# A change to a kernel

A Trainium2 kernel in raw Bass. Each change is traced through the code before it is run; then its result is given, and at the end why.

## The inputs

From the reference program:

~~~python
D_MODEL = 1024
BATCH = 1
SEQ = 256
DEPTH = 1
CTX_LEN = 256
GRID_W = 64
A_HEADS = 4
A_DK = 128
A_DV = 128
A_KW = A_HEADS * A_DK
A_VW = A_HEADS * A_DV
A_CHUNK = 64
B_GROUPS = 4
B_GW = 128
B_W = B_GROUPS * B_GW
B_CHUNK = 2 * GRID_W
D_FF = -(-8 * D_MODEL // (3 * 256)) * 256
N_MOD = 6
EPS = 1e-6
CTX_STATE_COLS = 2 * A_KW + A_VW
SPLIT_IDX = (A_KW, 2 * A_KW, 2 * A_KW + A_VW, 3 * A_KW + A_VW, 3 * A_KW + 2 * A_VW,
             3 * A_KW + 2 * A_VW + B_W, 3 * A_KW + 2 * A_VW + 2 * B_W,
             3 * A_KW + 2 * A_VW + 2 * B_W + D_MODEL)
IN_COLS = 3 * A_KW + 2 * A_VW + 2 * B_W + 2 * D_MODEL
DEPTH_2 = 2
N_MIXERS = 2
N_SB_LAYERS = (DEPTH_2 + 1) // 2
N_MLA_LAYERS = DEPTH_2 // 2
Q_BLOCK = 128
SB_HEADS = 16
SB_HEAD_DIM = D_MODEL // SB_HEADS
MLA_HEADS = 16
MLA_Q_LORA = 256
MLA_KV_LORA = 128
MLA_NOPE_DIM = 64
MLA_ROPE_DIM = 32
MLA_V_DIM = 64
ROPE_THETA = 10000.0
D_FF_2 = 2816
FFN_RESIDUAL_WEIGHT = 0.5
N_NORMS_PER_LAYER = 6
def setup_inputs(seed=0):
    out = dict(first_inputs(seed))
    for name, value in second_inputs(seed + 1).items():
        if name != "x":
            out[name + "_2"] = value
    return out
def setup_inputs(seed=0):
    import zlib
    import numpy as np
    out = dict(_drawn_inputs(seed))
    spreads = {}
    factors = {'ctx': 4.762,
     'c_ctx': 6.229,
     'b_mod': 3.159,
     'g_norm_a': 2.827,
     'ln_v_g': 5.714,
     'ln_v_b': 36.357,
     'b_s': 3.184,
     'mla_q_norm_2': 3.235}
    for name, (base, spread) in spreads.items():
        noise = np.random.default_rng([zlib.crc32(name.encode()), seed]).standard_normal(out[name].shape)
        drawn = base * np.exp(spread * noise) if base else spread * noise
        out[name] = __import__('jax').numpy.asarray(drawn.astype(out[name].dtype))
    for name, factor in factors.items():
        out[name] = (out[name] * factor).astype(out[name].dtype)
    return out
~~~

## The kernel

This version passes the check below. Parts that the changes do not touch are left out, as marked.

~~~python
from contextlib import ExitStack
import concourse.bass as bass
from concourse import mybir
F32 = mybir.dt.float32
F32R = mybir.dt.float32r
I32 = mybir.dt.int32
ALU = mybir.AluOpType
ACT = mybir.ActivationFunctionType
AX = mybir.AxisListType.X
P = 128
T = 256
D = 1024
KD = D // P
FT = 22
# ... lines 15 to 21 stand in the diff
MW = 448
PARTS = {"up": 4, "sbv": 4, "mla": 4, "mod": 1, "down": 1, "wo": 1, "sbo": 1, "mlao": 1}
C_ID, C_ONE, C_TRI, C_NEG, C_INV, C_SGN, C_SEL, C_END = 0, 128, 256, 384, 512, 513, 514, 516
S_CC, S_BMOD, S_GMIX, S_GFFN, S_GFIN, S_GNA, S_LBG, S_NG2, S_QN, S_KVN, S_END = (
    0, 16, 64, 72, 80, 88, 89, 105, 201, 203, 204)
def weight_plan():
    plan = [("win", i, 1024) for i in (0, 2, 1, *range(3, 20))]
    nxt = 8
    for i in range(10, 22):
        n = 2 if i < 14 else 1
        plan += [("mod", nxt + z, 2048) for z in range(n)]
        nxt += n
        plan += [("win", 2 * i + z, 1024) for z in range(2)]
    plan += [("wpa", i, 1024) for i in range(4)] + [("wpb", i, 1024) for i in range(4)]
    plan += [("wo", i, 1024) for i in range(8)]
    for v in range(7):
        if v == 2:
            plan += [("sbv", i, 1024) for i in range(8)]
            plan += [("sbqk", i, 1024) for i in range(16)]
            plan += [("sbo", i, 1024) for i in range(8)]
        elif v == 5:
            plan += [("mla", i, 2 * MW) for i in range(4)]
            plan += [("mlakv", i, 1024) for i in range(2)]
            plan += [("mlaq", i, 1024) for i in range(4)]
            plan += [("mlao", i, 1024) for i in range(8)]
        else:
            plan += [("up", UP * FFN[v] + i, 1024) for i in range(UP)]
            plan += [("down", FT * FFN[v] + i, 1024) for i in range(FT)]
    return plan
class Values:
    def __init__(self):
        self.value, self.count, self.sems, self.known = {}, {}, {}, False
    def sig(self, kind, *of):
        n = self.count[kind] = self.count.get(kind, 0) + 1
        assert self.value.setdefault((kind, *of), n) == n, (kind, of)
        return (self.sems.get(kind), 1)
    def at(self, kind, *of):
        return (self.sems[kind], self.value[kind, *of]) if self.known else (None, 0)
    def kinds(self):
        kinds = list(self.count)
        self.count, self.known = {}, True
        return kinds
class Ring:
    def __init__(self, tiles):
        self.tiles, self.place = tiles, {}
        self.restart()
    def restart(self):
        self.i, self.free, self.held = 0, {}, set()
    def take(self, name, free):
        n = len(self.tiles)
        while self.i % n in self.held:
            self.i += 1
        z, self.i = self.i % n, self.i + 1
        before = self.free.get(z)
        self.place[name], self.free[z] = z, free
        return self.tiles[z], before
    def hold(self, name):
        self.held.add(self.place[name])
    def release(self, name):
        self.held.remove(self.place[name])
    def of(self, name):
        return self.tiles[self.place.get(name, 0)]
class Pass:
    def op(self, *args, **more):
        return self
    matmul = transpose = activation = tensor_tensor = tensor_scalar = scalar_tensor_tensor = op
    tensor_copy = tensor_reduce = tensor_tensor_scan = reciprocal = memset = bn_stats = bn_aggr = op
    stream_shuffle = affine_select = preload_act_table_set = dma_start = then_inc = wait_ge = op
class Port:
    def __init__(self, eng):
# ... lines 92 to 96 left out
def build(nc, a, out):
# ... lines 98 to 100 left out
    with ctx:
# ... lines 102 to 144 left out
        BANK = Ring([ctx.enter_context(nc.psum_tensor(f"PS{i}", [P, 512], F32)) for i in range(8)])
# ... lines 146 to 206 left out
        GH = ph("GH", 16, [P, FT, T], F32R)
        GL = ph("GL", 38, [P, FT, T], F32R)
        VT = ph("VT", 16, [P, 2, 1024])
        OH = ph("OH", 24, [P, 8, T], F32R)
        OL = ph("OL", 32, [P, 8, T], F32R)
# ... lines 212 to 286 left out
        def block_end(b, h):
            name = {0: ("wo",), 3: ("sbo_",), 6: ("mlao_",)}.get(b, ("dn", b - 1))
            return [(*name, h, n) for n in range(2)], at(*name, FT - 1 if name[0] == "dn" else KD - 1, h)
        def pe_program(pe, e):
# ... lines 291 to 404 left out
            for c in range(2):
                BANK.hold(("fg", 0, c))
# ... lines 407 to 415 left out
            for c in range(2):
                BANK.release(("fg", 0, c))
# ... lines 418 to 592 left out
                        m.then_inc(*sig("gt", v, j, h))
                    yield
            def wide(name, kind, i, h, free, lh, ll, first, last):
                w, wl, split = weights(kind, i)
                pe.wait_ge(*split)
                if first:
                    for n in range(2):
                        o_, empty = bank((*name, h, n), free(n))
                        pe.wait_ge(*empty)
                b2 = [BANK.of((*name, h, n)) for n in range(2)]
                for z, (l, r) in enumerate(((lh, w), (lh, wl), (ll, w))):
                    for n in range(2):
                        m = e.matmul(b2[n][:, :], l, r[:, n * 512:(n + 1) * 512], start=(first and z == 0),
                                     stop=(last and z == 2), skip_group_check=True)
                return m
            def narrow(name, kind, i, h, free, first, last, between=None, n=512):
                w, wl, split = weights(kind, i)
                pe.wait_ge(*split)
                if first:
                    o_, empty = bank(name, free)
                    pe.wait_ge(*empty)
                o_ = BANK.of(name)
                for y in range(2):
                    k = 2 * (i % 4) + y
                    l, ll = XH[:, k, h * P:(h + 1) * P], XL[:, k, h * P:(h + 1) * P]
                    s = slice(y * n, (y + 1) * n)
                    e.matmul(o_[:, 0:n], l, w[:, s], start=(k == 0), stop=False, skip_group_check=True)
                    e.matmul(o_[:, 0:n], l, wl[:, s], start=False, stop=False, skip_group_check=True)
                    m = e.matmul(o_[:, 0:n], ll, w[:, s], start=False, stop=(k == KD - 1), skip_group_check=True)
                    if between and not y:
                        next(between)
                return m
            def lagged(n, step, came, left):
                for p in range(n + LAG):
                    if p < n:
                        step(p, 0)
                    if came is not None and p == LAG - 1:
                        turn(came, 1, 0)
                        turn(came, 1, 1)
                    if p >= LAG:
                        step(p - LAG, 1)
                    if left is not None and p >= n + LAG - 2:
                        turn(left, 0, p - n - LAG + 2)
            def out_step(name, kind, xh, xl, low, free):
                def step(p, h):
                    pe.wait_ge(*low(p, h))
                    m = wide((name,), kind, p, h, lambda n: free(h, n), xh[:, p, h * P:(h + 1) * P],
                             xl[:, p, h * P:(h + 1) * P], p == 0, p == KD - 1)
                    if h or p == KD - 1:
                        m.then_inc(*sig(name, p, h))
                        used[chunk[kind, p]] = (name, p, h)
                return step
            def ffn(v):
                def step(p, h):
                    between = None
                    if p >= 7 and p % 4 == 3 and p <= UP + 3:
                        between = turn_gated(v, p // 4 - 1, h)
                        next(between)
                    if p < UP:
                        j, c = p // 4, p % 4
                        pe.wait_ge(*at("xl", v, h, c // 2))
                        m = narrow(("up", v, j, h), "up", UP * FFN[v] + p, h, ("gg", v, j, h), c == 0, c == 3, between)
                        if h or c == 3:
                            m.then_inc(*sig("up", v, p, h))
                        used[chunk["up", UP * FFN[v] + p]] = ("up", v, p, 1)
                    else:
                        d = p - UP
                        pe.wait_ge(*at("gl", v, d // 2, h))
                        m = wide(("dn", v), "down", FT * FFN[v] + d, h,
                                 lambda n: ("y", v + 1, h, n) if v == 0 else ("x", v + 1, h, 0),
                                 GH[:, d, h * P:(h + 1) * P], GL[:, d, h * P:(h + 1) * P], d == 0, d == FT - 1)
                        if between:
                            next(between)
                        if h or d == FT - 1:
                            m.then_inc(*sig("dn", v, d, h))
                        used[chunk["down", FT * FFN[v] + d]] = ("dn", v, d, 1)
                lagged(UP + FT, step, v, v + 1 if v < 6 else None)
            lagged(KD, out_step("wo", "wo", MH, ML, lambda p, h: at("ml", p // 2), lambda h, n: ("y", 0, h, n)), None, 0)
            ffn(0)
            ffn(1)
            def sv_step(p, h):
                n, c = p // 4, p % 4
                pe.wait_ge(*at("xl", 2, h, c // 2))
                m = narrow(("sv", n, h), "sbv", p, h, ("svc", n, h), c == 0, c == 3)
                if h or c == 3:
                    m.then_inc(*sig("sv", p, h))
                used[chunk["sbv", p]] = ("sv", p, 1)
            lagged(KD, sv_step, 2, None)
            def rows_spread(b):
                o_, empty = bank(("rk", b), ("rkc", b))
                pe.wait_ge(*at("rr", b, 1, "x"))
                pe.wait_ge(*empty)
                turned_rows(o_, RP[:, b, :], 0, 2).then_inc(*sig("rk", b))
            def sb_back(h):
                p0 = 64 * (h % 2)
                if h % 2 == 0:
                    b, empty = bank(("sbo", h // 2), ("ol", 2, h // 2))
                    pe.wait_ge(*empty)
                b, aw = BANK.of(("sbo", h // 2)), AW.of(("aw", h))
                pe.wait_ge(*at("awm", h, 1))
                pe.wait_ge(*at("svc", 1, 1))
                v = lambda t: VT[:, t, h * 64:h * 64 + 64]
                e.matmul(b[p0:p0 + 64, 0:256], v(0), aw[:, 0:256], start=True, stop=False, skip_group_check=True)
                e.matmul(b[p0:p0 + 64, 128:256], v(1), aw[:, 256:384], start=False, stop=True,
                         skip_group_check=True).then_inc(*sig("sbo", h))
            def sb_mid(h):
                b, sp = BANK.of(("sbs", h)), SPB.of(("sp_", h))
                pe.wait_ge(*at("spm", h, 1))
                pe.wait_ge(*at("dve", "nu"))
                e.matmul(b[:, 0:256], NU[:, 0, :], sp[:, 0:256], start=False, stop=False, skip_group_check=True)
                e.matmul(b[:, 128:256], NU[:, 1, :], sp[:, 256:384], start=False, stop=False, skip_group_check=True)
                e.matmul(b[:, 256:384], NU[:, 0, :], sp[:, 256:384], start=False, stop=True,
                         skip_group_check=True).then_inc(*sig("sbm", h))
            def sb_scores(h):
                p0, qk = 64 * (h % 2), QK.of(("qk", h // 2))
                b, empty = bank(("sbs", h), ("aw", h))
                kT = lambda t: qk[p0:p0 + 64, 1, t * P:(t + 1) * P]
                pe.wait_ge(*at("qk", h // 2, 1))
                pe.wait_ge(*empty)
                e.matmul(b[:, 0:256], kT(0), qk[p0:p0 + 64, 0, :], start=True, stop=False, skip_group_check=True)
                e.matmul(b[:, 256:384], kT(1), qk[p0:p0 + 64, 0, P:T], start=False, stop=False,
                         skip_group_check=True).then_inc(*sig("sbs", h))
            sbo_step = out_step("sbo_", "sbo", OH, OL, lambda p, h: at("ol", 2, p), lambda h, n: ("x", 3, h, 0))
            for pr in range(10):
                if pr < 8:
                    pair("sbqk", pr, ("sqk", pr), ("qk", pr, 1), XH, XL, at("xl", 2, 1, 1))
                if pr == 0:
                    rows_spread(2)
                if pr == 8:
                    for k in range(6):
                        sbo_step(k, 0)
                if pr >= 2:
                    sb_back(2 * pr - 4)
# ... lines 726 to 732 stand in the diff
                    sb_mid(2 * pr - 1)
# ... lines 734 to 740 stand in the diff
            ffn(3)
            ffn(4)
            o_, empty = bank(("ktab",), ("act", "ktab"))
            pe.wait_ge(*at("dve", "tab"))
            pe.wait_ge(*empty)
            for t in range(2):
                m = e.transpose(o_[:, t * P:(t + 1) * P], TAB[:, 0, t * P:(t + 1) * P], IDN)
            m.then_inc(*sig("pe", "ktab"))
            def mla_step(p, h):
                pe.wait_ge(*at("xl", 5, h, p // 2))
                m = narrow(("mp", h), "mla", p, h, ("cn", h, 3), p == 0, p == 3, n=MW)
                if h or p == 3:
                    m.then_inc(*sig("mp", p, h))
                used[chunk["mla", p]] = ("mp", p, 1)
            def latents_turned(h):
                o_, empty = bank(("ct", h), ("kr", h))
                pe.wait_ge(*at("cn", h, 3))
                pe.wait_ge(*empty)
                for y in range(4):
                    m = e.transpose(o_[:, y * P:(y + 1) * P], CN[:, h, y * P:(y + 1) * P], IDN)
                m.then_inc(*sig("ct", h))
            def keys(h, z):
                w, wl, split = weights("mlakv", 0)
                o_, empty = bank(("kk", h, z), ("kf", h, z, 1))
                pe.wait_ge(*split)
                pe.wait_ge(*at("cl", h))
                pe.wait_ge(*empty)
                hs = slice(h * P, (h + 1) * P)
                for y in range(4):
                    c = slice((4 * z + y) * P, (4 * z + y + 1) * P)
                    m = three(o_[:, y * P:(y + 1) * P], w[:, c], wl[:, c], CH[:, 2, hs], CL[:, 2, hs], True, True)
                m.then_inc(*sig("kk", h, z))
                used[chunk["mlakv", 0]] = ("kk", h, z)
            def values(h):
                w, wl, split = weights("mlakv", 1)
                hs = slice(h * P, (h + 1) * P)
                pe.wait_ge(*split)
                pe.wait_ge(*at("cl", h))
                for n in range(2):
                    o_, empty = bank(("vl", h, n), ("dve" if n else "act", "vl", h))
                    c = slice(n * 512, (n + 1) * 512)
                    pe.wait_ge(*empty)
                    three(o_[:, :], CH[:, 2, hs], CL[:, 2, hs], w[:, c], wl[:, c], True,
                          True).then_inc(*sig("vl", h, n))
                used[chunk["mlakv", 1]] = ("vl", h, 1)
            def queries(x):
                o_, empty = bank(("mq", x), ("qf", x))
                pe.wait_ge(*at("cl", 1))
                pe.wait_ge(*empty)
                for y in range(2):
                    c = slice((2 * x + y) % 8 * P, (2 * x + y) % 8 * P + P)
                    for k in range(2):
                        w, wl, split = weights("mlaq", x // 4 * 2 + k)
                        pe.wait_ge(*split)
                        m = three(o_[:, y * T:(y + 1) * T], w[:, c], wl[:, c], CH[:, k, :], CL[:, k, :], k == 0, k == 1)
                m.then_inc(*sig("mq", x))
                used[chunk["mlaq", x // 4 * 2]] = used[chunk["mlaq", x // 4 * 2 + 1]] = ("mq", x)
            def scores(h, i):
                o_, empty = bank(("ms", h, i), ("ex", h, i, 1 if h else 3))
                pe.wait_ge(*at("qf", i if h else 2 * i + 1))
                pe.wait_ge(*at("kf", h, i // (4 if h else 2), 1))
                pe.wait_ge(*at("kr_", i // 2 if h else i))
                pe.wait_ge(*at("dve", "tab"))
                pe.wait_ge(*empty)
                for y in range(2 if h else 4):
                    x, n = (2 * i + y, T) if h else (4 * i + y, P)
                    e.matmul(o_[:, y * n:(y + 1) * n], QF[:, x, h * P:(h + 1) * P], KF[:, x, 0:n], start=(y == 0),
                             stop=False, skip_group_check=True)
                if h:
                    masked = o_[:, :].rearrange("p (a b c) -> p a b c", a=2, b=2)[:, :, 1, :]
                else:
                    masked = four(o_[:, :])
                e.matmul(masked, IDNR[:, :], NEGR[:, :].unsqueeze(1).to_broadcast([P, 2 if h else 4, P]), start=False,
                         stop=True, skip_group_check=True).then_inc(*sig("ms", h, i))
            def weights_turned(h, i):
                o_, empty = bank(("mt", h, i), ("pt", h, i))
                px = PX.of(("px", h, i))
                pe.wait_ge(*at("ex", h, i, 1 if h else 3))
                pe.wait_ge(*empty)
                for y in range(4):
                    m = e.transpose(o_[:, y * P:(y + 1) * P], px[:, y * P:(y + 1) * P], IDN)
                m.then_inc(*sig("mt", h, i))
            def mixed(h, i):
                g = i // 2 if h else i
                if h == 0 or i % 2 == 0:
                    o_, empty = bank(("mo", h, g), ("ot", h, g))
                    pe.wait_ge(*empty)
                o_, pt = BANK.of(("mo", h, g)), PT.of(("pt", h, i))
                pe.wait_ge(*at("pt", h, i))
                pe.wait_ge(*at("act", "vl", h))
                pe.wait_ge(*at("dve", "vl", h))
                first = h == 0 or i % 2 == 0
                for y in range(2 if h else 4):
                    x = 2 * i + y if h else 4 * i + y
                    for t in range(h + 1):
                        m = e.matmul(o_[:, x % 4 * 65:x % 4 * 65 + 65], pt[:, (y * (h + 1) + t) * P:(y * (h + 1) + t + 1) * P],
                                     VA[:, t, x * 65:x * 65 + 65], start=(first and y == 0 and t == 0), stop=(t == h),
                                     skip_group_check=True)
                m.then_inc(*sig("mo", h, i))
            def mixed_turned(h, z):
                o_, empty = bank(("ott", h, z), ("ol", 5, h, z))
                pe.wait_ge(*at("ot", h, 2 * z + 1))
                pe.wait_ge(*empty)
                for y in range(4):
                    m = e.transpose(o_[:, y * P:(y + 1) * P], OT[:, h, (4 * z + y) * P:(4 * z + y + 1) * P], IDN)
                m.then_inc(*sig("ott", h, z))
            for p in range(8):
                if p < 4:
                    mla_step(p, 0)
                if p == 3:
                    turn(5, 1, 0)
                    turn(5, 1, 1)
                if p == 6:
                    latents_turned(0)
                if p >= 4:
# ... lines 856 to 863 stand in the diff
            values(1)
            queries(1)
            queries(2)
            queries(3)
            scores(0, 0)
            queries(4)
            queries(5)
            scores(0, 1)
            weights_turned(0, 0)
            queries(6)
            queries(7)
            scores(0, 2)
            mixed(0, 0)
            weights_turned(0, 1)
            scores(0, 3)
            scores(1, 0)
            mixed(0, 1)
            weights_turned(0, 2)
            scores(1, 1)
            mixed_turned(0, 0)
            mixed(0, 2)
            weights_turned(0, 3)
            weights_turned(1, 0)
            scores(1, 2)
            mlao_step = out_step("mlao_", "mlao", MOH, MOL, lambda p, h: at("ol", 5, h, p // 4),
                                 lambda h, n: ("x", 6, h, 0))
            mixed(0, 3)
            mixed(1, 0)
            weights_turned(1, 1)
            scores(1, 3)
            for i in range(2, 9):
                if i == 3:
                    mixed_turned(0, 1)
                if i == 6:
                    mixed_turned(1, 0)
                mlao_step(i - 2, 0)
                if i == 2:
                    BANK.hold(("mlao_", 0, 0))
                    BANK.hold(("mlao_", 0, 1))
                mixed(1, i - 1)
                if i < 8:
                    weights_turned(1, i)
                if i < 6:
                    scores(1, i + 2)
            mlao_step(7, 0)
            BANK.release(("mlao_", 0, 0))
            BANK.release(("mlao_", 0, 1))
            for k in range(8):
                if k == 1:
                    mixed_turned(1, 1)
                mlao_step(k, 1)
                if 4 <= k <= 5:
                    turn(6, 0, k - 4)
            ffn(6)
        def act_program(ac, e):
            cursor = [0]
            def split(last):
                while cursor[0] <= min(last, len(plan) - 1):
                    j = cursor[0]
                    if plan[j][0] == "mod":
                        cursor[0] += 1
                        continue
                    s, c = slot[j], plan[j][2]
                    ac.wait_ge(s_raw[s], 16 * (j // SLOTS + 1))
                    e.activation(WH[s][:, 0:c], RAW[s][:, 0:c], ACT.Copy).then_inc(*sig("hi", j))
                    cursor[0] += 1
            def split_to(kind, i):
                split(chunk[kind, i if kind == "mod" else 2 * i + 1] + 5)
            def rows_in(n):
                e.dma_start(GROW[n % 2][:, :], a["grow"][n:n + 1, :].to_broadcast([P, D])).then_inc(s_grow[n % 2], 16)
# ... lines 934 to 1143 left out
                                 accum_out=sta[:, n:n + 1]).then_inc(*sig("sq", b, h, n))
            def root(b, h):
                sta = STA[:, 2 * b + h, :]
                ac.wait_ge(*(at("sq", b, h, 1) if b < 2 else at("rr", b, h, "sum")))
                s = sta[:, 0:1] if b < 2 else sta[:, 2:3]
                half = b in HALVED
                e.activation(sta[:, 3:4], s, ACT.Sqrt, bias=EPS4 if half else EPSV,
                             scale=(4.0 if half else 1.0) / D).then_inc(*sig("rq", b, h))
            def turned(b, h, z):
                ac.wait_ge(*at("tn", b, h, z))
                e.activation(XH[:, 4 * z:4 * z + 4, h * P:(h + 1) * P], four(TN.of(("tn", b, h, z))[:, :]),
                             ACT.Copy).then_inc(*sig("xh", b, h, z))
            def scale_of_input(b, h):
                sta = STA[:, 2 * b + h, :]
                ac.wait_ge(*at("x", b, h, 1))
                e.activation(JUNK[:, :], X[:, h, :], ACT.Square, accum_out=sta[:, 5:6]).then_inc(*sig("sq", b, h, "x"))
                ac.wait_ge(*at("sq", b, h, "x"))
                e.activation(sta[:, 6:7], sta[:, 5:6], ACT.Sqrt, bias=EPSV, scale=1.0 / D).then_inc(*sig("rq", b, h, "x"))
            def boundary(b, c0, between=None):
                if b < 2:
                    split(c0 + 3)
                square_of(b, 0, 0)
                if b == 6:
                    between()
                square_of(b, 0, 1)
                root(b, 0)
                if b == 6:
                    split(c0 + 2)
                    turned(b, 0, 0)
                    turned(b, 0, 1)
                    split(c0 + 4)
                elif b < 7:
                    split(c0 + 4)
                    turned(b, 0, 0)
                square_of(b, 1, 0)
                if b < 6:
                    turned(b, 0, 1)
                square_of(b, 1, 1)
                root(b, 1)
                if b < 7:
                    split(c0 + 6)
                    if b:
                        scale_of_input(b, 0)
                    turned(b, 1, 0)
                    turned(b, 1, 1)
                    if b == 5:
                        between()
                    if b:
                        scale_of_input(b, 1)
                ac.wait_ge(*at("x", b, 1, 1))
                for n in {0: (2,), 1: (3, 4)}.get(b, (b + 3,)):
                    if n < 9:
                        rows_in(n)
            def gate(v, j, h):
                sl, before = SL.take(("sl", v, j, h), ("gg", v, j, h))
                ac.wait_ge(*at("up", v, 4 * j + 3, h))
                ac.wait_ge(*after(before))
                g = BANK.of(("up", v, j, h))[:, 0:T]
                if v:
                    ac.wait_ge(*at("rr", v, h, "x"))
                    m = e.activation(sl[:, :], g, ACT.Silu, scale=RP[:, v, h:h + 1])
                else:
                    m = e.activation(sl[:, :], g, ACT.Silu)
                m.then_inc(*sig("sl", v, j, h))
            def gated(v, j, h):
                ac.wait_ge(*at("gt", v, j, h))
                e.activation(GH[:, 2 * j:2 * j + 2, h * P:(h + 1) * P], two(BANK.of(("gt", v, j, h))[:, 0:T]),
                             ACT.Copy).then_inc(*sig("gh", v, j, h))
            def ffn(v):
                e.preload_act_table_set("silu_and_others")
# ... lines 1214 to 1222 stand in the diff
                        gated(v, j - 1, 0)
                    if z == 3 and j < FT // 2:
                        gate(v, j, 0)
                    if p == UP + 7:
                        if v == 3:
                            angles()
                        e.preload_act_table_set("sqrt_and_others")
            def angles():
                ac.wait_ge(*at("dve", "ang", 7))
                e.activation(SIN[:, :], ANG[:, :], ACT.Sin).then_inc(*sig("act", "sin"))
                e.activation(NN[:, :], ANG[:, :], ACT.Abs).then_inc(*sig("act", "abs"))
                ac.wait_ge(*at("act", "abs"))
                e.activation(COS[:, :], NN[:, :], ACT.Sin, bias=PIV, scale=-1.0).then_inc(*sig("act", "cos"))
                e.activation(IDNR[:, :], IDN, ACT.Copy)
                e.activation(NEGR[:, :], NEGM, ACT.Copy).then_inc(*sig("act", "mask"))
            e.preload_act_table_set("sqrt_and_others")
            for p in range(KD):
                split(chunk["wo", 0] + p + AHEAD)
            boundary(0, chunk["up", 0])
            ffn(0)
            boundary(1, chunk["up", UP])
            ffn(1)
            boundary(2, chunk["sbv", 0])
            def values_kept(n, h):
                ac.wait_ge(*at("sv", 4 * n + 3, h))
                ac.wait_ge(*at("rr", 2, h, "x"))
                e.activation(VT[:, h, n * 512:(n + 1) * 512], BANK.of(("sv", n, h))[:, :], ACT.Copy,
                             scale=RP[:, 2, h:h + 1]).then_inc(*sig("svc", n, h))
            def rows_kept_of(b, dst):
                ac.wait_ge(*at("rk", b))
                e.activation(dst[:, :], BANK.of(("rk", b))[:, 0:T], ACT.Copy).then_inc(*sig("rkc", b))
            e.preload_act_table_set("natural_log_exp_and_others")
            for p in range(KD):
                split(chunk["sbv", 0] + p + AHEAD)
                if p == 3:
                    values_kept(0, 0)
            values_kept(0, 1)
            values_kept(1, 0)
            split(chunk["sbqk", 0] + 4)
            values_kept(1, 1)
            rows_kept_of(2, RK)
            def heads_out(pr, done):
                ac.wait_ge(*done)
                e.activation(OH[:, pr, :], BANK.of(("sbo", pr))[:, 0:T],
                             ACT.Copy).then_inc(*sig("oh", 2, pr))
            for pr in range(10):
                if 1 <= pr <= 8:
                    hs = (2 * pr - 2, 2 * pr - 1)
                    for h in hs:
                        ab, before = AB.take(("ab", h), ("ln", h))
                        ac.wait_ge(*at("sbs", h))
                        ac.wait_ge(*after(before))
                        e.activation(ab[:, :], BANK.of(("sbs", h))[:, 0:384], ACT.Abs).then_inc(*sig("ab", h, 0))
                    for h in hs:
                        ab = AB.of(("ab", h))
                        ac.wait_ge(*at("ab", h, 0))
                        e.activation(ab[:, :], ab[:, :], ACT.Exp, scale=-1.0).then_inc(*sig("ab", h, 1))
                    for h in hs:
                        ln, before = LNB.take(("ln", h), ("sp_", h))
                        ac.wait_ge(*at("ab", h, 1))
                        ac.wait_ge(*after(before))
                        e.activation(ln[:, :], AB.of(("ab", h))[:, :], ACT.Ln, bias=ONE[:, 0:1]).then_inc(*sig("ln", h))
                if pr >= 2:
                    heads_out(pr - 2, at("sbo", 2 * pr - 3))
                if 1 <= pr <= 8:
                    for h in hs:
                        aw, before = AW.take(("aw", h), ("sbo", h))
                        ac.wait_ge(*at("sbm", h))
                        ac.wait_ge(*after(before))
                        e.activation(aw[:, :], BANK.of(("sbs", h))[:, 0:384], ACT.Exp).then_inc(*sig("aw", h))
                split(chunk["sbqk", 0] + min(2 * pr + max(5, min(pr + 2, 9)), 26))
            e.preload_act_table_set("sqrt_and_others")
            boundary(3, chunk["up", UP * FFN[3]])
            e.dma_start(POS[:, :], a["pos"].to_broadcast([P, T])).then_inc(s_pos, 16)
            ffn(3)
            boundary(4, chunk["up", UP * FFN[4]])
# ... lines 1299 to 1308 left out
            def latents_turned(h):
                hs = slice(h * P, (h + 1) * P)
                ac.wait_ge(*at("cg", h))
                e.activation(KR[:, hs], BANK.of(("ct", h))[:, 384:512], ACT.Copy, scale=MSC).then_inc(*sig("kr", h))
                e.activation(CH[:, :, hs], TN.of(("cg", h))[:, 0:384].rearrange("p (a b) -> p a b", a=3),
                             ACT.Copy).then_inc(*sig("ch", h))
# ... lines 1315 to 1361 left out
            latents_turned(0)
# ... lines 1363 to 1365 left out
            latents_turned(1)
# ... lines 1367 to 1405 left out
            split(chunk["up", UP * FFN[6] + 1])
            boundary(6, chunk["up", UP * FFN[6]], lambda: mixed_turned(1, 1))
            ffn(6)
            boundary(7, None)
        def dve_program(dv, e):
# ... lines 1411 to 1835 left out
                added(b, 0)
                if b < 2:
                    split(c0 + 3)
                sum_of(b, 0)
                inverse(b, 0)
                renewed(b, 0, 0)
                renewed(b, 0, 1)
                if b == 6:
                    split(c0 + 2)
                    scaled(b, 0, 0)
                    turned(b, 0, 0)
                    scaled(b, 0, 1)
                    turned(b, 0, 1)
                    split(c0 + 3)
                elif b < 7:
                    split(c0 + 3)
                    scaled(b, 0, 0)
                    turned(b, 0, 0)
                    scaled(b, 0, 1)
                updates(b, 1)
                if b < 6:
                    turned(b, 0, 1)
                added(b, 1)
                sum_of(b, 1)
                if b < 7:
                    split(c0 + 4)
                inverse(b, 1)
                renewed(b, 1, 0)
                renewed(b, 1, 1)
                if b < 7:
                    if b < 2:
                        scaled(b, 1, 0)
                        split(c0 + 5)
                        turned(b, 1, 0)
                        if b:
                            scale_of_input(b, 0)
                        scaled(b, 1, 1)
                        turned(b, 1, 1)
                    else:
                        split(c0 + 5)
                        scale_of_input(b, 0)
                        if b == 5:
                            scale_of_latents(0)
                        scaled(b, 1, 0)
                        scaled(b, 1, 1)
                        turned(b, 1, 0)
                        turned(b, 1, 1)
                    if b == 5:
                        between()
                    split(c0 + 6)
                    if b:
                        scale_of_input(b, 1)
            def gate(v, j, h):
                gg, before = GG.take(("gg", v, j, h), ("gt", v, j, h))
                dv.wait_ge(*at("sl", v, j, h))
                dv.wait_ge(*after(before))
                u, sl = BANK.of(("up", v, j, h))[:, T:2 * T], SL.of(("sl", v, j, h))
                if v:
                    m = e.scalar_tensor_tensor(gg[:, :], u, RP[:, v, h:h + 1], sl[:, :], ALU.mult, ALU.mult)
                else:
                    m = e.tensor_tensor(gg[:, :], u, sl[:, :], ALU.mult)
                m.then_inc(*sig("gg", v, j, h))
            def gated(v, j, h):
                hs = slice(h * P, (h + 1) * P)
                dv.wait_ge(*at("gh", v, j, h))
                e.tensor_tensor(GL[:, 2 * j:2 * j + 2, hs], two(BANK.of(("gt", v, j, h))[:, 0:T]),
                                GH[:, 2 * j:2 * j + 2, hs].bitcast(F32), ALU.subtract).then_inc(*sig("gl", v, j, h))
            def ffn(v):
                c0 = chunk["up", UP * FFN[v]]
                for p in range(UP + FT):
# ... lines 1906 to 1916 stand in the diff
                        angles()
            def angles():
                dv.wait_ge(s_pos, 16)
                e.tensor_copy(ANG[:, :], POS[:, :]).then_inc(*sig("dve", "ang", 0))
                dv.wait_ge(*at("dve", "ang", 0))
                e.tensor_scalar(ANG[:, :], ANG[:, :], CST[:, C_INV:C_INV + 1], None, ALU.mult).then_inc(*sig("dve", "ang", 1))
                dv.wait_ge(*at("dve", "ang", 1))
                e.tensor_scalar(NN[:, :], ANG[:, :], 0.15915494309189535, 12582912.0, ALU.mult,
                                ALU.add).then_inc(*sig("dve", "ang", 2))
                dv.wait_ge(*at("dve", "ang", 2))
                e.tensor_scalar(NM[:, :], NN[:, :], 12582912.0, None, ALU.subtract).then_inc(*sig("dve", "ang", 3))
                for z, c in enumerate((6.28125, 0.0019340515136718750, 1.2556659146e-06)):
                    dv.wait_ge(*at("dve", "ang", 3 + z))
                    e.scalar_tensor_tensor(ANG[:, :], NM[:, :], -c, ANG[:, :], ALU.mult,
                                           ALU.add).then_inc(*sig("dve", "ang", 4 + z))
                dv.wait_ge(*at("dve", "ang", 6))
                e.tensor_scalar(ANG[:, :], ANG[:, :], 3.1415925, -3.1415925, ALU.min, ALU.max).then_inc(*sig("dve", "ang", 7))
                dv.wait_ge(*at("act", "sin"))
                dv.wait_ge(*at("act", "mask"))
                for z, p0 in enumerate((64, 0)):
                    r = slice(p0 + 32, p0 + 64)
                    e.memset(TAB[64 - p0:128 - p0, z, :], 1.0)
                    e.tensor_copy(TAB[p0:p0 + 32, z, :], COS[p0:p0 + 32, :])
                    m = e.tensor_scalar(TAB[r, z, :], SIN[r, :], CST[r, C_SGN:C_SGN + 1], None, ALU.mult)
                m.then_inc(*sig("dve", "tab"))
            for p in range(KD):
                split(chunk["wo", 0] + p + AHEAD)
            boundary(0, chunk["up", 0])
            ffn(0)
            boundary(1, chunk["up", UP])
            ffn(1)
            boundary(2, chunk["sbv", 0])
            dv.wait_ge(*at("dn", 1, FT - 1, 1))
            e.tensor_scalar(NU[:, 0, :], TRI, -1.0, None, ALU.mult)
            e.tensor_scalar(NU[:, 1, :], ONE, -1.0, None, ALU.mult).then_inc(*sig("dve", "nu"))
            for p in range(KD):
                split(chunk["sbv", 0] + p + AHEAD)
            split(chunk["sbqk", 0] + 4)
            def heads_out(pr):
                dv.wait_ge(*at("oh", 2, pr))
                e.tensor_tensor(OL[:, pr, :], BANK.of(("sbo", pr))[:, 0:T],
                                OH[:, pr, :].bitcast(F32), ALU.subtract).then_inc(*sig("ol", 2, pr))
            for pr in range(10):
                if 1 <= pr <= 8:
                    for h in (2 * pr - 2, 2 * pr - 1):
                        sp, before = SPB.take(("sp_", h), ("sbm", h))
                        dv.wait_ge(*at("ln", h))
                        dv.wait_ge(*after(before))
                        e.scalar_tensor_tensor(sp[:, :], BANK.of(("sbs", h))[:, 0:384], 0.0, LNB.of(("ln", h))[:, :],
                                               ALU.max, ALU.add).then_inc(*sig("sp_", h))
                if pr >= 2:
                    heads_out(pr - 2)
                if pr < 8:
                    qk, before = QK.take(("qk", pr), ("sbs", 2 * pr + 1))
                    b, rb = BANK.of(("sqk", pr)), RK
                    dv.wait_ge(*at("sqk", pr))
                    dv.wait_ge(*at("rkc", 2))
                    dv.wait_ge(*after(before))
                    e.scalar_tensor_tensor(qk[:, 0, :], b[:, 0:T], 0.125, rb[:, :], ALU.mult,
                                           ALU.mult).then_inc(*sig("qk", pr, 0))
                    e.tensor_tensor(qk[:, 1, :], b[:, T:2 * T], rb[:, :], ALU.mult).then_inc(*sig("qk", pr, 1))
                split(chunk["sbqk", 0] + min(2 * pr + max(5, min(pr + 2, 9)), 26))
            boundary(3, chunk["up", UP * FFN[3]])
            ffn(3)
            boundary(4, chunk["up", UP * FFN[4]])
            ffn(4)
            def latents(h):
                b, nrm, rp = BANK.of(("mp", h)), NRM[:, h, :], RP[:, 5, h:h + 1]
                dv.wait_ge(*at("lrq", h))
                e.reciprocal(nrm[:, 6:8], nrm[:, 4:6]).then_inc(*sig("lat", h, "inverse"))
# ... lines 1987 to 2087 left out
            split(chunk["up", UP * FFN[6] + 1])
            boundary(6, chunk["up", UP * FFN[6]], lambda: mixed_turned(1, 1))
# ... lines 2090 to 2150 left out
def kernel(**inputs):
# ... lines 2152 to 2166 left out
    def gated(w):
        return cols(w.reshape(D, 2, FT // 2, 2 * P).transpose(0, 2, 1, 3).reshape(D, 2 * FT * P), 4 * P)
# ... lines 2169 to 2197 left out
    up = [g["w_up"][0]] + list(g["ffn_w_in_2"].reshape(4, D, 2 * FT * P))
    down = [g["w_down"][0]] + list(g["ffn_w_out_2"].reshape(4, FT * P, D))
# ... lines 2200 to 2238 left out
~~~

## The check

Each version is built for the chip and then run in the instruction-level simulator with its race detector on. The run must end, and the outputs must be finite and agree with the reference within bounds. A version can fail by a data race, a semaphore race, a deadlock, NaN or inf, wrong values, a read of memory that it has not written, or a refusal by the build. The simulator fills memory that was never written with NaN and refuses most reads of bytes that still belong to an earlier tile.

## Change 1, to the kernel above

~~~diff
--- before.py
+++ after.py
@@ -15,7 +15,7 @@
 EPS = 1e-6
 SLOTS = 10
 AHEAD = 3
-LAG = 4
+LAG = 5
 UP = 44
 FFN = {0: 0, 1: 1, 3: 2, 4: 3, 6: 4}
 NEG = -1e30
@@ -726,7 +726,8 @@
                     sb_back(2 * pr - 3)
                 if pr >= 8:
                     sbo_step(2 * pr - 16, 1)
-                    sbo_step(2 * pr - 15, 1)
+                    if pr == 8:
+                        sbo_step(1, 1)
                     sbo_step(pr - 2, 0)
                 if 1 <= pr <= 8:
                     sb_mid(2 * pr - 2)
@@ -734,7 +735,7 @@
                 if pr < 8:
                     sb_scores(2 * pr)
                     sb_scores(2 * pr + 1)
-            for k in range(4, 8):
+            for k in range(3, 8):
                 sbo_step(k, 1)
                 if k >= 6:
                     turn(3, 0, k - 6)
@@ -856,8 +857,8 @@
                     mla_step(p - 4, 1)
             keys(0, 0)
             keys(0, 1)
+            latents_turned(1)
             values(0)
-            latents_turned(1)
             keys(1, 0)
             keys(1, 1)
             queries(0)
@@ -1214,9 +1215,9 @@
                 c0 = chunk["up", UP * FFN[v]]
                 for p in range(UP + FT):
                     j, z = p // 4, p % 4
-                    if z == 0 and 3 <= j < FT // 2 + 3:
+                    if z == 1 and 3 <= j < FT // 2 + 3:
                         gated(v, j - 3, 1)
-                    if z == 0 and 2 <= j < FT // 2 + 2:
+                    if z == 1 and 2 <= j < FT // 2 + 2:
                         gate(v, j - 2, 1)
                     split(c0 + p + AHEAD)
                     if z == 3 and 1 <= j < FT // 2 + 1:
@@ -1906,11 +1907,11 @@
                     j, z = p // 4, p % 4
                     if z == 0 and 1 <= j < FT // 2 + 1:
                         gate(v, j - 1, 0)
-                    if z == 0 and 2 <= j < FT // 2 + 2:
+                    if z == 1 and 2 <= j < FT // 2 + 2:
                         gate(v, j - 2, 1)
                     if z == 1 and 2 <= j < FT // 2 + 2:
                         gated(v, j - 2, 0)
-                    if z == 1 and 3 <= j < FT // 2 + 3:
+                    if z == 2 and 3 <= j < FT // 2 + 3:
                         gated(v, j - 3, 1)
                     split(c0 + p + AHEAD)
                     if p == UP + 7 and v == 3:
~~~

### Trace

Step 1. The diff, in order.
- `LAG = 5`: shifts the h=1 half of every `lagged` loop (wo, ffn, sbv). It touches the order of `BANK.take`, `turn` and the `used` chunks.
- The sbo loop at pr 8 and 9: pr=9 no longer issues step (3,1), and the tail starts at k=3. It touches the "sbo_" banks and signals.
- `latents_turned(1)` moves before `values(0)`: banks "ct" and "vl".
- ACT ffn: `gated(j-3,1)` and `gate(j-2,1)` move from z=0 to z=1.
- DVE ffn: `gate(j-2,1)` moves to z=1 and `gated(j-3,1)` to z=2.

Step 2. `lagged` in wo, n=8. The outer index q runs 0..12, issuing step(q,0) for q<8 and step(q-5,1) for q≥5. `came` is None. The left turns are at q≥11 with index q-11, giving 0 and 1. step(7,0) is at q=7, so h=0 is complete by then. h=1 runs from q=5 to q=12. All sixteen steps occur once. For `came`, the turns fall at q=4, before step(0,1) at q=5, so XH for h=1 is turned before it is read. The indices are sound.

Step 3. Weight slots, with SLOTS=10. The raw load code is left out; taking reuse as chunk j waiting for the use of chunk j-10, trip p on ACT and DVE runs `split(c0 + p + AHEAD)`, chunk p+3, which needs chunk p-7 used at h=1. That is PE q=p-2. Does PE at q=p-2 need anything from trip p or later? step(q,0) needs chunk q, split at trip q-3. That is earlier, so the weight path has room.

Step 4. ffn signals in a middle group. up(j,0) ends at q=4j+3 and ACT gates it at trip 4j+3. up(j,1) ends at step(4j+3,1), q=4j+8. ACT gate(j,1) is now at trip 4j+9 and DVE gate(j,1) also at 4j+9. `between` for (j,0) is at q=4j+7 and for (j,1) at q=4j+12. The latter needs gg(j,1) from DVE trip 4j+9, whose earlier splits reach chunk 4j+11, needing q=4j+6. No cycle here. The last ACT `gated(10,1)` is at trip 53 and the last DVE one at trip 54, both below 66, so none is dropped.

Step 5. PSUM bank order in a middle group. At q=4j: up(j,0), then `step(4j-5,1)` runs `turn_gated(v, j-3, 1)`, taking gt(j-3,1). At q=4j+1: up(j-1,1). At q=4j+3: gt(j-1,0). That is four takes per four trips, and the ring has eight banks. up(j+2,0) takes the bank of up(j,0), freed by gg(j,0) at DVE trip 4j+4, in time. gt(j-1,1) at q=4j+8 takes that of gt(j-3,1), freed by gl at DVE trip 4j+2. The steady state holds.

Step 6. Does the ring hold where up meets down? Down takes two banks for h=0 in `wide` when d=0, and they stay live until `step(65,0)`. `take` skips only entries in `held`; the printed `wide`, `step` and `lagged` contain no `hold`. The takes from q=44 are:
- q=44, step(44,0): dn(0,n0) is 1, dn(0,n1) is 2.
- q=44, step(39,1): 39%4=3 and 39≤47, so gt(8,1) is 3.
- q=45, step(40,1): c=0, so up(10,1) is 4.
- q=47, step(47,0): gt(10,0) is 5.
- q=48, step(43,1): gt(9,1) is 6.
- q=49, step(44,1): dn(1,n0) is 7, dn(1,n1) is 8.
- q=52, step(47,1): gt(10,1) is 9.
With eight banks, the ninth take lands on the bank of dn(0,n0).

Step 7. Comparison with LAG=4, to make the count concrete. There, gt(8,1) comes from step(39,1) at q=43, before dn(0). From q=44 the takes are dn(0) twice, up(10,1), gt(10,0), gt(9,1), dn(1) twice and gt(10,1). That is exactly eight. The old lag filled the ring exactly; the new lag places one more take behind dn(0).

Step 8. What does take 9 wait for? The free event registered by `wide` for ffn(0) is `("y", v + 1, h, n)`, that is ("y",1,0,0). For the later ffns it is ("x",v+1,0,0). By its name and the free rule this event comes from the boundary's consumption of the finished down result; `block_end` names ("dn", b-1) at FT-1 as the producer boundary b depends on. ("dn",0,21,0) is signalled by PE step(65,0) at q=65. PE is in order and stands at q=52 inside `turn_gated`, so it never reaches q=65. The consumer waits for PE and PE waits for the consumer.

Step 9. The head of `turn_gated` and the helper `bank` are left out. ACT and DVE read `BANK.of(("gt", v, j, h))`, so the name is placed in this ring, and the other takes unpack `o_, empty` and wait on `empty`. If that wait were missing, the transposes would overwrite the live dn sum instead. Nothing printed suggests that.

Step 10. sbo: pr=8 issues (0..5,0), (0,1), (1,1) and (6,0); pr=9 issues (2,1) and (7,0); the tail issues (3..7,1). Each occurs once. `latents_turned(1)` waits for cn(1,3), following the last mla_step; its DVE and ACT partners are partly left out, and it is reached only after ffn(4). The sbv loop has no `between`, and its four narrow takes fit. These do not precede the stall in ffn(0).

Step 11. The first fault met is take 9 in ffn(0), on every schedule, because the cycle lies in program order and semaphore waits. The forecast is a deadlock: PE should wait for the release of its own unfinished down-projection bank. The residual doubt is a hidden hold or different allocation in the omitted lines.

Verdict before the run: it deadlocks (chance of passing: 6 in 100).

### Result

The version deadlocked.

~~~text
DeadlockException: Deadlock detected!
simulate(): machine quiescent with 76 timeline(s) still parked — deadlock:
  core 0 I-11821: parked on SemWait { wait: SyncWait { sync_type: semaphore, id: 169, ant_name: Some("s_hi"), wait_mode: sem_ge_imm, wait_value: Some(117), wait_reg: None }, receive_overhead_ns: 7 }
  core 0 I-13500: parked on SemWait { wait: SyncWait { sync_type: semaphore, id: 232, ant_name: Some("s_sp_"), wait_mode: sem_ge_imm, wait_value: Some(1), wait_reg: None }, receive_overhead_ns: 35 }
[cut]
~~~

## Trying a fix

Steps 6 to 8 found it. `s_hi` 117 is likely up/down chunk 56 of ffn(0) (44+8+8+57, mods skipped): ACT stops before it at trip 53, awaiting gt(10,1); `s_sp_` 1 waits downstream. The message is cut. The ring must skip both h=0 down banks while they accumulate.

~~~diff
--- before.py
+++ after.py
@@ -664,4 +664,7 @@
                         if between:
                             next(between)
+                        if h == 0 and d in (0, FT - 1):
+                            for n in range(2):
+                                (BANK.release if d else BANK.hold)(("dn", v, 0, n))
                         if h or d == FT - 1:
                             m.then_inc(*sig("dn", v, d, h))
~~~

With both banks held, gt(10,1) at q=52 lands on the bank of gt(8,1), whose last reader is at DVE trip 46. The release at q=65 precedes the turns at q=69 and q=70. Later takes rotate: in the next ffn up(1,0) inherits dn(1,n0), freed by the boundary without further PE work. The remaining risk is the moved `latents_turned(1)`, whose partners are partly left out, or another fault hidden by this deadlock. Chance of passing: 82 in 100.

The patched version passed the check.

The pass confirms the cause: with both h=0 down banks skipped, every `ffn` runs to its end, and so do the moved `latents_turned(1)` and the sbo loop. Those hunks were not tested alone, and the patched version was not run on a chip. The patch cures the fault and keeps the whole change. It leaves six banks for new takes from q=44 to q=65, and no printed place needs the same repair.

## Why change 1 failed

The deciding rule stands in `Ring.take`: it steps over held entries only, so a bank still being summed is handed out again after eight takes, together with its free event. Such a take is safe only if that event does not depend on later work of PE. Before the change the count alone protected these lines; no `hold` did. In-order matmuls and unmet waits would hang a chip too (not run there).

The trace in hindsight. The forecast was right, and by the real cause. Steps 6 to 8 decided it, and their nine takes hold on a recount. Steps 8 and 9 rested on left-out lines: the head of `turn_gated`, the helper `bank`, and the place where "y" is signalled. The results support both, since the run stopped instead of giving wrong values, and the patched version differs only by holding the two h=0 banks from q=44 to q=65. Step 3 assumed the slot reuse rule, which the value 117 does not test. The doubt about a hidden hold in step 11 is closed by the deadlock and by the repair, which adds the hold. Step 10's view that the other moves are harmless is supported by the patched version, which keeps them.

To carry over. When a software-pipeline lag changes, recount the takes from a round-robin bank ring while a long accumulation is open, and compare with the ring's size; one extra take can wait on the accumulator's own completion.
